# A change to a kernel

A Trainium2 kernel in Tile. Each change is traced through the code before it is run; then its result is given, and at the end why.

## The inputs

From the reference program:

~~~python
D_MODEL = 1024
BATCH = 1
SEQ = 256
DEPTH = 1
HEAD_DIM = 64
ATTN_HEADS = 8
ATTN_WIDTH = ATTN_HEADS * HEAD_DIM
ROPE_DIM = HEAD_DIM // 4
ROPE_THETA = 500000.0
DILATED_PATTERNS = ((128, 1), (512, 4), (2048, 16))
HG_HEADS = 4
HG_EXPAND = 128
HG_VDIM = 128
HG_KDIM = HG_HEADS * HG_EXPAND
HG_WIDTH = HG_HEADS * HG_VDIM
HG_CHUNK = 64
MIX_WIDTH = ATTN_WIDTH + HG_WIDTH
IN_SIZES = (ATTN_WIDTH, ATTN_WIDTH, ATTN_WIDTH, HG_KDIM, HG_KDIM, HG_WIDTH, HG_WIDTH)
IN_COLS = sum(IN_SIZES)
D_FF = 2816
EPS = 1e-6
NEG_INF = -1e30
DEPTH_2 = 2
CHUNK = 64
D_A = D_MODEL // 2
S5_H = 16
S5_G = D_A // S5_H
S5_P = 64
DT_MIN = 1e-3
DT_MAX = 1e-1
D_B = D_MODEL - D_A
POOL_WINDOWS = (2, 4, 8, 16)
POOL_GROUPS = len(POOL_WINDOWS)
POOL_C = D_B // POOL_GROUPS
SB_HEADS = 16
SB_HEAD_DIM = D_MODEL // SB_HEADS
SB_BLOCK = 128
N_EXPERTS = 16
N_EXPERT_GROUPS = 4
EXPERTS_PER_GROUP = N_EXPERTS // N_EXPERT_GROUPS
TOP_K = 2
D_EXPERT = 512
PLE_DIM = 256
LN_EPS = 1e-5
F32 = jnp.float32
def setup_inputs(seed=0):
    out = dict(first_inputs(seed))
    for name, value in second_inputs(seed + 1).items():
        if name != "x":
            out[name + "_2"] = value
    return out
def setup_inputs(seed=0):
    import zlib
    import numpy as np
    out = dict(_drawn_inputs(seed))
    spreads = {}
    factors = {'q_norm': 3.985,
     'k_norm': 4.227,
     's5_lambda_re_2': 64.0,
     's5_b_re_2': 3.438,
     'ffn2_norm': 3.438,
     's5_b_im_2': 6.584,
     's5_c_re_2': 2.778,
     's5_c_im_2': 3.234,
     'ln_ffn_g_2': 2.814,
     'ln_ffn_b_2': 2.954}
    for name, (base, spread) in spreads.items():
        noise = np.random.default_rng([zlib.crc32(name.encode()), seed]).standard_normal(out[name].shape)
        drawn = base * np.exp(spread * noise) if base else spread * noise
        out[name] = jnp.asarray(drawn.astype(out[name].dtype))
    for name, factor in factors.items():
        out[name] = (out[name] * factor).astype(out[name].dtype)
    return out
~~~

## The kernel

This version passes the check below. Parts that the changes do not touch are left out, as marked.

~~~python
from contextlib import ExitStack
import concourse.bass as bass
import concourse.tile as tile
from concourse import mybir
from concourse._compat import with_exitstack
F32 = mybir.dt.float32
F32R = mybir.dt.float32r
BF = mybir.dt.bfloat16
I32 = mybir.dt.int32
AF = mybir.ActivationFunctionType
OP = mybir.AluOpType
AX = mybir.AxisListType
P = 128
D = 1024
T = 256
DFF = 2816
NE = 16
DE = 512
CAP = 64
ALPHA = 4.0 ** 0.25
NEG = -1e30
C_ROPE, C_POOL, C_IOTA = 0, 32, 96
O_UNEG, O_LT, O_HG, O_LOW, O_CNT = 0, 128, 256, 384, 400
NCST, NONCE = 160, 784
V_HGO, V_PSC, V_LB0, V_LB1, V_D, V_LRE, V_LIM, V_LDT = 0, 1, 5, 9, 13, 17, 33, 49
V_G = 65
NVEC = 153
G_FFN1, G_MIX, G_FFN2 = 8, 9, 10
RING, RING3, H3 = 11, 13, 6
SPLIT = 832
PLE = (0, 0, 0, 2, 5, 8)
S5 = ("U0 U0 O0 U1 O0 O1 U1 O1 O2 V0 O2 V0 W0 W1 O3 V1 O3 V1 W2 W3 Y0 Y0 Y1 Y1 p0 p1 Y2 Y2 P4 Y3 Y3 G0 G1 "
      "P5 G2 G3 p2 p3 P6 L0 L1 L2 L3 P7 P0 P1")
MIX = ("q0 q0 q0 q0 q0 q1 q1 q1 q1 q1 A0 A1 A0 v0 A0 A1 v0 v0 v0 h0 A1 A0 h0 A0 h0 A1 A1 h0 f0 f0 A2 f0 "
       "f0 A2 d0 i0 A3 A2 A3 i0 A2 A2 A3 A3 A3 i0 i0 r0 g0 r0 r0 r0 g0 r0 g0 r0 g0 r0 P0 g0 P1 g0 P2 P3 "
       "P4 P5")
STICK = ("V0 V0 V0 V0 Q0 Q0 Q0 Q0 A0 Q1 Q1 A0 A1 Q1 A0 Q1 A1 A0 A1 A2 Q2 Q2 A1 A2 Q2 A3 A3 A2 Q2 A3 A2 A3 "
         "A4 V1 A5 V1 A4 V1 A4 V1 A5 A4 Q3 Q3 A5 Q3 Q3 A6 A5 P0 A7 P1 A6 P2 A6 P3 A7 A6 P4 A7 A7 P5")
@with_exitstack
def transformer_kernel(ctx: ExitStack, tc: tile.TileContext, A, out, stop=None):
    nc = tc.nc
    PE, V, S, G = nc.tensor, nc.vector, nc.scalar, nc.gpsimd
    cpool = ctx.enter_context(tc.tile_pool(name="cst", bufs=1))
    hpool = ctx.enter_context(tc.tile_pool(name="h", bufs=8))
    rpool = ctx.enter_context(tc.tile_pool(name="r", bufs=RING))
    xpool = ctx.enter_context(tc.tile_pool(name="x", bufs=4))
    qpool = ctx.enter_context(tc.tile_pool(name="q", bufs=9))
    mpool = ctx.enter_context(tc.tile_pool(name="m", bufs=1))
    spool = ctx.enter_context(tc.tile_pool(name="s", bufs=7))
    psum = ctx.enter_context(tc.tile_pool(name="ps", bufs=4, space=bass.MemoryType.PSUM))
    pacc = ctx.enter_context(tc.tile_pool(name="pa", bufs=4, space=bass.MemoryType.PSUM))
    def tl(pool, tag, cols, shape, dt, name, bufs=None):
# ... lines 53 to 56 left out
        t = pool.tile([P, cols], dt, tag=tag, name=name, bufs=bufs)
# ... lines 58 to 65 left out
    cur = {}
    def H(shape, dt=F32, name="h"):
        return tl(hpool, "h", 1024, shape, dt, name)
    def M(shape, dt=F32, name="m", wide=None):
        if wide is None and cur["both"]:
            cur["m_n"] = (cur.get("m_n", -1) + 1) % (H3 + RING3)
            wide = cur["m_n"] >= H3
        if wide:
            return tl(mpool, "r3", 1024, shape, dt, name, RING3)
        return tl(mpool, "m", 1024, shape, dt, name, H3)
    cur["both"] = True
    def X(shape, dt=F32, name="x"):
        return tl(xpool, "x", 1024, shape, dt, name)
    def XH(shape, dt=F32, name="xh"):
        return tl(xpool, "xh", 1024, shape, dt, name)
    def Q(shape, dt=F32, name="q"):
        return tl(qpool, "q", 512, shape, dt, name)
    def SM(shape, dt=F32, name="s"):
        return tl(spool, "s", 64, shape, dt, name)
    def PT(shape, name="pt"):
        return tl(psum, "t", 512, shape, F32, name)
    def PA(shape, name="pa"):
        return tl(pacc, "a", 512, shape, F32, name)
    LEAD_FIRST = [G,V,V,G]
    LEAD_MIX, LEAD_FFN, LEAD_S5, LEAD_STICK = [G, V, V, V], [G, V, V, V], [G, G, G, G], [G,G]
    LEND = [X, XH] * 4 + [H] * 4
    def fb(ap):
        return ap.bitcast(F32)
    first = XH([P], name="first")
    vec = cpool.tile([P, NVEC], F32, name="vec")
    cst = cpool.tile([P, NCST], F32, name="cst")
# ... lines 97 to 110 left out
    cm05 = cpool.tile([P, 4], F32, name="cm05")
    G.memset(cm05, -0.5)
    qkn = cpool.tile([P, 144], F32, name="qkn")
    hgm = cpool.tile([P, P], mybir.dt.uint8, name="hgm")
    low = cpool.tile([P, 16], mybir.dt.uint8, name="low")
    identr = cpool.tile([P, P], F32R, name="identr")
    ident = fb(identr)
    G.tensor_copy(identr, first)
    mone = cpool.tile([P, 1], F32R, name="mone")
    uneg = cpool.tile([P, P], F32R, name="uneg")
    oneb = cpool.tile([P, 1], BF, name="oneb")
    ltb = cpool.tile([P, P], BF, name="ltb")
    rw = cpool.tile([P, 8, NE], F32, name="rw")
    def late_constants():
        once = M([O_CNT], name="once")
        for i in (G.dma_start(once, A["once"][:, :O_CNT]), G.dma_start(cst, A["cst"]), G.dma_start(qkn, A["qkn"].to_broadcast([P, 144])),
                  G.dma_start(rw, A["router_w"])):
            after(i, cur["g"])
        G.tensor_copy(hgm, once[:, O_HG:O_HG + P])
        G.tensor_copy(low, once[:, O_LOW:O_LOW + 16])
        G.tensor_copy(uneg, once[:, O_UNEG:O_UNEG + P])
        G.memset(once[:, :1], -1.0)
        G.tensor_copy(mone, once[:, :1])
        G.memset(oneb, 1.0)
        G.tensor_copy(ltb, once[:, O_LT:O_LT + P])
    specs = []
    def rows(ap, r0, nr, c0, ncol):
        return ap[r0:r0 + nr * P, c0:c0 + ncol].rearrange("(k p) f -> p k f", p=P)
    def ffn_specs(n):
        w1, w3, w2 = A[n + "_w1"], A[n + "_w3"], A[n + "_w2"]
        for g in range(12):
            if g < 11:
                for w in (w1, w3):
                    for k in range(2):
                        specs.append(rows(w, k * 512, 4, g * 256, 256))
            if g > 0:
                for k in range(2):
                    specs.append(rows(w2, (g - 1) * 256 + k * P, 1, 0, 1024))
    def nat_specs(w, c0):
        for k in range(4):
            specs.append(rows(w, k * 256, 2, c0, 512))
    def tr_specs(w, c0):
        for k in range(2):
            specs.append(rows(w, k * 512, 4, c0, 256))
    def out_specs(w, nk=8):
        for k in range(nk):
            specs.append(rows(w, k * P, 1, 0, 1024))
# ... lines 158 to 176 left out
    def moe_specs(i):
        gate = [rows(A["ple_gate"][i], k * P, 1, 0, 1024) for k in range(8)]
        def up(w, p):
            for k in range(4):
                for e in (2 * p, 2 * p + 1):
                    specs.append(rows(A[w][i, e], k * 256, 2, 0, 512))
# ... lines 183 to 207 left out
    class Stream:
        def __init__(self):
            self.n, self.pos, self.tiles, self.loads = 0, 0, [], []
            self.ring, self.third, self.lent = 0, None, {}
        def slot(self, shape, name):
            if self.n in self.lent:
                return self.lent[self.n](shape, F32, name)
            self.ring += 1
            if self.third is not None and (self.ring - self.third - 1) % (RING + RING3) < RING3:
                return tl(mpool, "r3", 1024, shape, F32, name, RING3)
            return tl(rpool, "r", 1024, shape, F32, name)
        def depth(self):
            return RING + sum(n >= self.pos for n in self.lent) + (0 if self.third is None else RING3)
        def ahead(self, n):
            while self.n < min(len(specs), self.pos + n):
                ap = specs[self.n]
                t = self.slot([ap.shape[1], ap.shape[2]], f"w{self.n}")
                self.loads.append(nc.sync.dma_start(t, ap))
                self.tiles.append(t)
                self.n += 1
        def widen(self):
            self.third = self.ring
            cur["both"] = False
        def lend(self, slots, skip=0):
            self.lent.update((self.n + skip + i, slot) for i, slot in enumerate(slots))
            self.ahead(self.depth() - 1)
        def next(self):
            self.pos += 1
            self.ahead(1 if self.n < self.pos else 0)
            t = self.tiles[self.pos - 1]
            self.ahead(self.depth() - 1)
            return t
    W = Stream()
    def wsplit(eng=V):
        t = W.next()
        sh = list(t.shape[1:])
        hi, lo = XH(sh, F32R, "whi"), X(sh, F32R, "wlo")
        a = S.activation(hi, t, AF.Copy)
        if cur.get("lead_act"):
            behind = cur["lead_act"].pop(0)
            if behind:
                after(a, behind)
        if cur.get("lead"):
            eng = cur["lead"].pop(0)
            i = eng.tensor_tensor(lo, t, fb(hi), op=OP.subtract)
            if eng is V:
                after(i, cur["hold"])
            if eng is G:
                if "pow" in cur:
                    after(i, cur["pow"])
                cur["g"] = i
            return hi, lo
        i = eng.tensor_tensor(lo, t, fb(hi), op=OP.subtract)
        if eng is V and "hold" in cur:
            after(i, cur["hold"])
        return hi, lo
    def after(i, j):
        tc.add_manual_dep(i.ins, j.ins.name, mybir.DependencyInfo(
            mybir.DependencyClass.NoSync, mybir.DependencyReason.DATA), reason="order")
    def tables(name):
        i = S.preload_act_table_set(name)
        if "act" in cur:
            after(i, cur["act"])
    def split_to(hi, lo, src, scale=1.0):
        cur["act"] = S.activation(hi, src, AF.Copy if isinstance(scale, float) else AF.Identity, scale=scale)
        if isinstance(scale, float) and scale == 1.0:
            return V.tensor_tensor(lo, src, fb(hi), op=OP.subtract)
        return V.scalar_tensor_tensor(lo, src, scale, fb(hi), op0=OP.mult, op1=OP.subtract)
    def mm3(o, lh, ll, rh, rl, start, stop):
        PE.matmul(o, lh, rh, start=start, stop=False)
        PE.matmul(o, lh, rl, start=False, stop=False)
        PE.matmul(o, ll, rh, start=False, stop=stop)
    def mm(o, l, r, start=True, stop=True, **kw):
        PE.matmul(o, l, r, start=start, stop=stop, **kw)
    def rpow(o, i, eps):
        n = i.shape[-1]
        t = SM([n], name="rp")
        V.tensor_scalar(t, i, eps, None, op0=OP.add)
        cur["pow"] = G.tensor_tensor(o, t, cm05[:, :n], op=OP.pow)
    def rpow_wide(o, i, eps):
        x, t = SM([i.shape[-1]], name="rx"), SM([i.shape[-1]], name="rt")
        V.tensor_scalar(x, i, eps, None, op0=OP.add)
        S.activation(o, x, AF.Ln)
        S.activation(o, o, AF.Exp, scale=-0.5)
        V.tensor_tensor(t, o, o, op=OP.mult)
        V.scalar_tensor_tensor(t, t, -0.5, x, op0=OP.mult, op1=OP.mult)
        V.scalar_tensor_tensor(o, t, 1.5, o, op0=OP.add, op1=OP.mult)
    def transposed(src, name="xT"):
        hi = [H([4, T], F32R, name + "h") for _ in range(2)]
        lo = [H([4, T], F32R, name + "l") for _ in range(2)]
        for i in range(2):
            for kk in range(2):
                p = PT([4, P], name=name + "p")
                s = src[i][kk] if isinstance(src[i], list) else src[i][:, kk * 512:(kk + 1) * 512]
                for k in range(4):
                    PE.transpose(p[:, k, :], s[:, k * P:(k + 1) * P], ident)
                tk = slice(i * P, (i + 1) * P)
                cur["lo"] = split_to(hi[kk][:, :, tk], lo[kk][:, :, tk], p)
        return ([hi[k // 4][:, k % 4, :] for k in range(8)], [lo[k // 4][:, k % 4, :] for k in range(8)])
    def gains(row, n, behind=None):
        cur["gains"] = [H([D], name="gain") for _ in range(n)]
        for r in range(n):
            i = (nc.sync if behind else G).dma_start(cur["gains"][r], A["ln"][row + r:row + r + 1, :].to_broadcast([P, D]))
            if behind:
                after(i, behind)
    def rms_T(x, before=None):
        w = cur["gains"] if len(cur["gains"]) == 2 else [cur["gains"][0][:, j * 512:(j + 1) * 512] for j in range(2)]
        xn = [[Q([512], name="xn") for _ in range(2)] for _ in range(2)]
        for i in range(2):
# ... lines 317 to 333 left out
        xh, xl = rms_T(x, before)
# ... lines 335 to 340 left out
        acc = [[PA([512], name="yacc") for _ in range(2)] for _ in range(2)]
        def second(*groups):
            ws = [(g, hh, hl, k) + wsplit() for g, hh, hl in groups for k in range(2)]
            for i in range(2):
                c = slice(i * P, (i + 1) * P)
                order = [(w, j) for w in ws for j in range(2)]
                for (g, hh, hl, k, wh, wl), j in order:
                        d = slice(j * 512, (j + 1) * 512)
                        mm3(acc[i][j], hh[:, k, c], hl[:, k, c], wh[:, 0, d], wl[:, 0, d],
                            g == 0 and k == 0, g == 10 and k == 1)
# ... lines 351 to 374 left out
        def finish(i):
            for j in range(2):
                c = slice(j * 512, (j + 1) * 512)
                V.scalar_tensor_tensor(x[i][:, c], acc[i][j], 0.5, x[i][:, c], op0=OP.mult, op1=OP.add)
        return finish
    def natural_units(xh, xl):
        ps = [PA([512], name="nat") for _ in range(2)]
        for kk in range(4):
            wh, wl = wsplit()
            for k2 in range(2):
                k = kk * 2 + k2
                for i in range(2):
                    c = slice(i * P, (i + 1) * P)
                    mm3(ps[i], xh[k][:, c], xl[k][:, c], wh[:, k2, :], wl[:, k2, :], k == 0, k == 7)
            if kk < 3:
                yield
        return ps
    def transp_units(xh, xl):
        ws = [wsplit() for _ in range(2)]
        p = PA([2, T], name="tr")
        for sub in range(2):
            c = slice(sub * P, (sub + 1) * P)
            for k in range(8):
                wh, wl = ws[k // 4]
                mm3(p[:, sub, :], wh[:, k % 4, c], wl[:, k % 4, c], xh[k], xl[k], k == 0, k == 7)
            if sub == 0:
                yield
        return p
    def run(program, parts):
        gens = {}
        for n in program.split():
            if n not in gens:
                gens[n] = parts[n[0]](int(n[1]))
            next(gens[n], None)
        for n, g in gens.items():
            for _ in g:
                assert False, n
    def whole(units):
        try:
            while True:
                next(units)
        except StopIteration as e:
            return e.value
    def natural(xh, xl):
        return whole(natural_units(xh, xl))
    def transp(xh, xl):
        return whole(transp_units(xh, xl))
    class Project:
        def __init__(self, n=8):
            self.acc = [[PA([512], name="oacc") for _ in range(2)] for _ in range(2)]
            self.k, self.n = 0, n
        def add(self, *chunks):
            ws = [wsplit() for _ in chunks]
            for i in range(2):
                order = [(n, j) for n in range(len(chunks)) for j in range(2)]
                for n, j in order:
                        mh, ml = chunks[n]
                        c = slice(j * 512, (j + 1) * 512)
                        k = self.k + n
                        mm3(self.acc[i][j], mh[:, i * P:(i + 1) * P], ml[:, i * P:(i + 1) * P],
                            ws[n][0][:, 0, c], ws[n][1][:, 0, c], k == 0, k == self.n - 1)
            self.k += len(chunks)
        def finish(self, x, scale):
            def f(i):
                for j in range(2):
                    c = slice(j * 512, (j + 1) * 512)
                    V.scalar_tensor_tensor(x[i][:, c], x[i][:, c], scale, self.acc[i][j], op0=OP.mult, op1=OP.add)
                return x[i][:, :512], x[i][:, 512:]
            return f
    def project_out(chunks, x, scale, last=3):
        pr = Project(len(chunks))
        for c in chunks[:-last]:
            pr.add(c)
        pr.add(*chunks[-last:])
        return pr.finish(x, scale)
    def mixer(x, before):
        xh, xl = rms_T(x, before)
# ... lines 452 to 456 left out
        chunks = [(mh[k // 4][:, k % 4, :], ml[k // 4][:, k % 4, :]) for k in range(8)]
# ... lines 458 to 506 left out
        hi = M([2, 512], name="hi")
        def values(d):
            def f(c):
                ps = yield from natural_units(xh, xl)
                for i in range(2):
                    S.copy(d[:, i, :], ps[i])
            return f
# ... lines 514 to 561 left out
        def queries(_):
            for g in range(2):
                p = yield from transp_units(xh, xl)
                S.copy(hq[:, 2 * g:2 * g + 2, :], p)
                if g == 0:
                    yield
        def gates(_):
            for g in range(2):
                p = yield from transp_units(xh, xl)
                cur["act"] = S.activation(a[:, 2 * g:2 * g + 2, :], p, AF.Sigmoid)
                if g == 0:
                    yield
# ... lines 574 to 661 left out
        def project(k):
            if not pj:
                pj.append(Project())
            pj[0].add(*(chunks[j] for j in ((k,) if k < 5 else (5, 6, 7))))
            yield
# ... lines 667 to 669 left out
    def cmul(orr, oi, ar, ai, br, bi, tmp, eng=None):
        e = eng or V
        e.tensor_tensor(tmp[0], ar, br, op=OP.mult)
        e.tensor_tensor(tmp[1], ai, bi, op=OP.mult)
        e.tensor_tensor(orr, tmp[0], tmp[1], op=OP.subtract)
        e.tensor_tensor(tmp[0], ar, bi, op=OP.mult)
        e.tensor_tensor(tmp[1], ai, br, op=OP.mult)
        return e.tensor_tensor(oi, tmp[0], tmp[1], op=OP.add)
    def s5_prep(pr):
        z = M([28, 16], name="s5z", wide=True)
        lre, lim = vec[:, V_LRE:V_LRE + 16], vec[:, V_LIM:V_LIM + 16]
        dt, mag, ang, sn, cs, half = (z[:, n, :] for n in range(6))
# ... lines 682 to 687 left out
        def bcast(q):
            return q[:, :, None].to_broadcast([P, 16, 32])
# ... lines 690 to 722 left out
        def powers():
            cmul(*pw[1], lbr, lbi, lbr, lbi, t, G)
            cmul(*pw[2], *pw[1], lbr, lbi, t, G)
            cmul(*pw[3], *pw[1], *pw[1], t, G)
            G.tensor_tensor(r4, mag, mag, op=OP.mult)
            G.tensor_tensor(r4, r4, r4, op=OP.mult)
            cmul(*un[0], cs, sn, cs, sn, t, G)
            cmul(*un[1], *un[0], *un[0], t, G)
# ... lines 731 to 743 left out
                        G.tensor_copy(pr["ws"][o][:, ri, :, 3 - n, :], cur_[ri][:, 4 * o:4 * o + 4, :])
# ... lines 745 to 771 left out
        def outputs():
            pr["cy"] = [M([2, 16, 32], name="cy", wide=n < 2) for n in range(4)]
            c = pr["bc"][1]
            for n in range(4):
                tmp = M([2, 16, 32], name="ctmp", wide=True)
                tmp = [tmp[:, 0], tmp[:, 1]]
                cy = pr["cy"][n]
                cmul(cy[:, 0], cy[:, 1], c[:, 0], c[:, 1], bcast(pw[n][0]), bcast(pw[n][1]), tmp, G)
                V.tensor_scalar(cy[:, 1], cy[:, 1], -1.0, None, op0=OP.mult)
        def tables():
            E = pr["E"] = [M([16, 64], name="er", wide=True), M([16, 64], name="ei", wide=True)]
# ... lines 783 to 801 left out
    def s5_pool(x, pr, before):
        for i in range(2):
            before(i)
        xh, xl = transposed(x)
# ... lines 806 to 873 left out
        def inputs(c):
            p = yield from transp_units(xh, xl)
            S.copy(us[:, c], p)
            uT.append(us[:, c])
        def pool_inputs(c):
            p = yield from transp_units(xh, xl)
            vT.append(Q([2, T], name="vT"))
            S.copy(vT[c], p)
        mh = [H([4, T], F32R, "mh") for _ in range(2)]
        ml = [H([4, T], F32R, "ml") for _ in range(2)]
        yh, yl = [H([4, T], F32R, n) for n in ("yh", "yl")]
        def pool(g):
            p = PT([T], name="pool")
            mm(p, pw[:, g, :], pooled[g])
            split_to(mh[1][:, g, :], ml[1][:, g, :], p, vec[:, V_PSC + g:V_PSC + g + 1])
            yield
        def gelu(o):
            y = yg[o // 2][:, o % 2, :]
            S.activation(y, y, AF.Gelu_apprx_tanh)
            split_to(yh[:, o, :], yl[:, o, :], y)
            yield
# ... lines 895 to 909 left out
        def project(n):
            if not po:
                po.append(Project())
            po[0].add(*((mh[k // 4][:, (k % 4), :], ml[k // 4][:, (k % 4), :]) for k in ((n,) if n != 1 else (1, 2, 3))))
            yield
        run(S5, {"U": inputs, "V": pool_inputs, "O": octet, "W": windows, "Y": output, "p": pool, "G": gelu, "L": glu,
                 "P": project})
        return po[0].finish(x, ALPHA)
    def ln_stats(halves, eps):
        st = SM([2, 6], name="bst")
        mv = SM([2], name="bmv")
        r = SM([2], name="brs")
        for j in range(2):
            cur["bn"] = V.bn_stats(st[:, j, :], halves[j])
        V.bn_aggr(mv, st.rearrange("p a b -> p (a b)"))
        rpow(r[:, 0:1], mv[:, 1:2], eps)
        cur["hold"] = V.scalar_tensor_tensor(r[:, 1:2], mv[:, 0:1], -1.0, r[:, 0:1], op0=OP.mult, op1=OP.mult)
        return r[:, 0:1], r[:, 1:2], mv[:, 0:1]
    def column(row, k):
        return vec[:, V_G + 8 * row + k:V_G + 8 * row + k + 1]
    def layer_norm_T(x, before, row, eps, then=None):
        qs, hi, lo = [[], []], [], []
        def allocate():
            hi.extend(H([4, T], F32R, "xTh") for _ in range(2))
            lo.extend(H([4, T], F32R, "xTl") for _ in range(2))
        def split(i):
            tk = slice(i * P, (i + 1) * P)
            for kk in range(2):
                split_to(hi[kk][:, :, tk], lo[kk][:, :, tk], qs[i][kk])
        def chunks():
            return ([hi[k // 4][:, k % 4, :] for k in range(8)], [lo[k // 4][:, k % 4, :] for k in range(8)])
        def later():
            allocate()
            split(0)
            split(1)
            return chunks()
        if not then:
            allocate()
        for i in range(2):
            halves = before(i)
            r, m, _ = ln_stats(halves, eps)
            cur["z"] = S.activation(x[i][:, :512], halves[0], AF.Identity, scale=r, bias=m)
            cur["zv"] = V.tensor_scalar(x[i][:, 512:], halves[1], r, m, op0=OP.mult, op1=OP.add)
        for i in range(2):
            if then:
                then(-1 - i, qs)
            for kk in range(2):
                p = PT([4, P], name="xTp")
                for k in range(4):
                    cur["xTp"] = PE.transpose(p[:, k, :], x[i][:, (4 * kk + k) * P:(4 * kk + k + 1) * P], ident)
                q = Q([4, P], name="xTq")
                qs[i].append(q)
                for k in range(4):
                    g, b = column(row, 4 * kk + k), column(row + 1, 4 * kk + k)
                    if kk and not (then and i == 0):
                        a = V.tensor_scalar(q[:, k, :], p[:, k, :], g, b, op0=OP.mult, op1=OP.add)
                        if not then:
                            cur["hold"] = a
                    else:
                        cur["q"] = S.activation(q[:, k, :], p[:, k, :], AF.Identity, scale=g, bias=b)
            if then:
                then(i, qs)
            else:
                split(i)
        if then:
            then(2, qs)
            return later
        return chunks()
    def layer_norm_out(before, eps):
        g, b = cur["gains"]
# ... lines 980 to 982 left out
        for i in range(2):
# ... lines 984 to 993 left out
            nc.sync.dma_start(out[i * P:(i + 1) * P, SPLIT:], o[i][:, SPLIT:])
    def onehot(rk, q):
        oh = Q([2, 4 * CAP], F32R, "oh")
        iota = cst[:, C_IOTA:C_IOTA + CAP][:, None, :].to_broadcast([P, 4, CAP])
        for t in range(2):
            V.tensor_tensor(oh[:, t, :].rearrange("p (e s) -> p e s", s=CAP), iota,
                            rk[:, t, 4 * q:4 * q + 4, None].to_broadcast([P, 4, CAP]), op=OP.is_equal)
        return oh
    def router(p, parts):
# ... lines 1003 to 1012 left out
        def better(v, n):
            ge, gt = Q([n, 4, 4], name="ge"), Q([n, 4, 4], name="gt")
            a, b = v[:, :, None, :].to_broadcast([P, n, 4, 4]), v[:, :, :, None].to_broadcast([P, n, 4, 4])
            V.tensor_tensor(ge, a, b, op=OP.is_ge)
            V.tensor_tensor(gt, a, b, op=OP.is_gt)
            V.copy_predicated(ge.rearrange("p n a b -> p n (a b)"), low[:, None, :].to_broadcast([P, n, 16]),
                              gt.rearrange("p n a b -> p n (a b)"))
            c = SM([n, 4], name="better")
            V.tensor_reduce(c.rearrange("p n a -> p (n a)"), ge.rearrange("p n a b -> p (n a) b"), axis=AX.X, op=OP.add)
            return c
# ... lines 1023 to 1026 left out
        V.tensor_scalar(one, one, 0.5, None, op0=OP.is_lt)
        ob = spool.tile([P, 2, NE], BF, tag="ob", name="ob", bufs=2)
# ... lines 1029 to 1032 left out
        mm(pk[:, 0, :], ltb, ob[:, 0, :])
        mm(pk[:, 1, :], oneb.to_broadcast([P, P]), ob[:, 0, :], stop=False)
        mm(pk[:, 1, :], ltb, ob[:, 1, :], start=False)
        mm(pk[:, 2, :], oneb.to_broadcast([P, P]), ob[:, 0, :], stop=False)
        cur["rank"] = PE.matmul(pk[:, 2, :], oneb.to_broadcast([P, P]), ob[:, 1, :], start=False, stop=True)
        parts.pop(0)("score", "rank")
        rk = SM([2, NE], name="rank")
        big = SM([2, NE], name="big")
        V.tensor_scalar(big, ob, 1.0, -1000.0, op0=OP.subtract, op1=OP.mult)
        V.tensor_tensor(rk, big, pk[:, 0:2, :], op=OP.add)
        oh = [onehot(rk, 0)]
        cn = SM([1], name="cn")
        V.tensor_reduce(cn, pk[:, 2, :], axis=AX.X, op=OP.max)
        ci = spool.tile([P, 1], I32, tag="ci", name="ci", bufs=2)
        V.tensor_copy(ci, cn)
        V.tensor_tensor(sc, sc, ob, op=OP.mult)
        ws = SM([2], name="wsum")
        V.tensor_reduce(ws, sc, axis=AX.X, op=OP.add)
        V.reciprocal(ws, ws)
        V.tensor_tensor(sc, sc, ws[:, :, None].to_broadcast([P, 2, NE]), op=OP.mult)
        late = SM([2, NE], name="late")
        V.tensor_scalar(late, rk, float(CAP), None, op0=OP.is_ge)
        V.scalar_tensor_tensor(late, late, 1.0 / ALPHA, sc, op0=OP.mult, op1=OP.mult)
        return oh, rk, sc, late, ci
    def slots_T(oh, sc, p):
        t_ = PT([T + NE], name="ohTp")
        for t in range(2):
            PE.transpose(t_[:, t * P:(t + 1) * P], fb(oh[p // 2])[:, t, p % 2 * P:(p % 2 + 1) * P], ident)
        for t in range(2):
            mm(t_[:, T:], fb(oh[p // 2])[:, t, p % 2 * P:(p % 2 + 1) * P], sc[:, t, :],
               start=t == 0, stop=t == 1)
        o, g = Q([T], F32R, "ohT"), SM([1], name="sgate")
        S.copy(o, t_[:, :T])
        for h in range(2):
            r, e = slice(h * 64, (h + 1) * 64), T + 2 * p + h
            V.tensor_scalar(g[r, :], t_[r, e:e + 1], 1.0 / ALPHA, None, op0=OP.mult)
        return o, g
    def ple_projection(i, pro):
        pt = Q([2, T], name="pT")
        S.dma_start(pt, A["pT"][:, i])
        pj = [W.next() for _ in range(2)]
        def part(t, j):
            def f(act, pe=None):
                c = slice(j * 512, (j + 1) * 512)
                p = PA([512], name="pro")
                for k in range(2):
                    a = PE.matmul(p, pt[:, k, t * P:(t + 1) * P], pj[k][:, 0, c], start=k == 0, stop=k == 1)
                    if pe:
                        after(a, cur[pe])
                a = S.activation(pro[t][:, c], p, AF.Copy, scale=1.0 / ALPHA)
                after(a, cur[act])
            return f
        return [part(t, j) for t in range(2) for j in range(2)]
    def moe_layer(i, x, before, row, eps, next_gains):
        pro = [M([D], name="pro") for _ in range(2)]
        nh = [M([D], F32R, "nh") for _ in range(2)]
        nl = [M([D], F32R, "nl") for _ in range(2)]
        parts = ple_projection(i, pro)
        xg = {}
        def gather(q, oh):
            xs = [H([4, T], name="xg") for _ in range(2)]
            for k2 in range(4):
                p = PT([2, T], name="xgp")
                for s in range(2):
                    k = 2 * k2 + s
                    for n, (t, src) in enumerate(((0, nh), (0, nl), (1, nh), (1, nl))):
                        mm(p[:, s, :], src[t][:, k * P:(k + 1) * P],
                           oh[q][:, t, :],
                           start=n == 0, stop=n == 3)
                for s in range(2):
                    k = 2 * k2 + s
                    o, g, b = xs[k // 4][:, k % 4, :], column(row, k), column(row + 1, k)
                    if s:
                        cur["xgv"] = V.tensor_scalar(o, p[:, s, :], g, b, op0=OP.mult, op1=OP.add)
                    else:
                        cur["xga"] = S.activation(o, p[:, s, :], AF.Identity, scale=g, bias=b)
            for k in range(8):
                xg[q, k] = xs[k // 4][:, k % 4, :]
        lg, routed = PA([2, NE], name="lg"), []
        def then(t, qs):
# ... lines 1113 to 1118 left out
            elif t == 1:
                for u in range(2):
                    for k in range(8):
                        cur["lg"] = PE.matmul(lg[:, u, :], qs[u][k // 4][:, k % 4, :], rw[:, k, :],
                                              start=k == 0, stop=k == 7)
                        if u == 0 and k == 0:
                            after(cur["lg"], cur["xTp"])
                after(V.tensor_tensor(nl[0], x[0], fb(nh[0]), op=OP.subtract), cur["zv"])
                after(S.copy(nh[1], x[1]), cur["q"])
                G.tensor_tensor(nl[1], x[1], fb(nh[1]), op=OP.subtract)
            elif t == 2:
                routed.extend(router(lg, parts))
                W.lend(LEND)
                gather(0, routed[0])
                W.lend([H, H])
                W.lend([X,XH]*2, 18)
        xT = layer_norm_T(x, before, row, eps, then)
        oh, rk, sc, late, ci = routed
        def up(p, h, chunks=range(4)):
            for kk in chunks:
                ws = [W.next() for _ in range(2)]
                for k2 in range(2):
                    k = 2 * kk + k2
                    for e in range(2):
                        c = (p % 2) * P + e * 64
                        mm(h[e * 64:(e + 1) * 64, :], xg[p // 2, k][:, c:c + 64], ws[e][:, k2, :],
                           start=k == 0, stop=k == 7)
        def hidden(h1, h3):
            s = Q([512], name="es")
            S.activation(s, h1, AF.Silu)
            V.tensor_tensor(s, s, h3, op=OP.mult)
            return s
        def hidden_T(s):
            ht = PT([4, P], name="ehT")
            for f in range(4):
                PE.transpose(ht[:, f, :], s[:, f * P:(f + 1) * P], ident)
            hT = Q([4, P], name="ehTs")
            S.copy(hT, ht)
            return hT
        def down(p, hT, sg):
            ys = [PT([512], name="ey") for _ in range(2)]
            for f in range(4):
                ws = [W.next() for _ in range(2)]
                for j in range(2):
                    for e in range(2):
                        mm(ys[j][e * 64:(e + 1) * 64, :], hT[:, f, e * 64:(e + 1) * 64],
                           ws[e][:, 0, j * 512:(j + 1) * 512], start=f == 0, stop=f == 3)
            y = [(Q([512], F32R, "yh"), Q([512], F32R, "yl")) for _ in range(2)]
            for j in range(2):
                split_to(*y[j], ys[j], sg)
            return y
        def combine(p, y, o):
            skip = dict(skip_group_check=True) if p >= last else {}
            for t in range(2):
                o_ = o[:, t * P:(t + 1) * P]
                cs = [PT([512], name="early") for _ in range(2)] if p < last else comb[t]
                for j in range(2):
                    mm(cs[j], o_, y[j][0], start=p <= last, stop=False, **skip)
                for j in range(2):
                    mm(cs[j], o_, y[j][1], start=False, stop=p < last or p == 7, **skip)
                    if p < last:
                        d = slice(j * 512, (j + 1) * 512)
                        if p == 0:
                            V.tensor_copy(x[t][:, d], cs[j])
                        else:
                            V.tensor_tensor(x[t][:, d], x[t][:, d], cs[j], op=OP.add)
        last = len(PLE) - 3
        acc = [[PA([512], name="gacc") for _ in range(2)] for _ in range(2)]
        def gate(k):
            wh, wl = wsplit(G)
            for t in range(2):
                for j in range(2):
                    c = slice(j * 512, (j + 1) * 512)
                    tk = slice(t * P, (t + 1) * P)
                    mm3(acc[t][j], xTh[k][:, tk], xTl[k][:, tk], wh[:, 0, c], wl[:, 0, c], k == 0, k == 7)
        h1, h3 = PT([512], name="h1"), PT([512], name="h3")
        up(0, h1)
        up(0, h3)
        s = hidden(h1, h3)
        for p in range(8):
            if p == 4:
                v = nc.values_load(ci[0:1, 0:1], min_val=0, max_val=T)
                with tc.If(v > CAP):
                    overflow(i, x, nh, nl, late, row)
            if p < 7:
                h1 = PT([512], name="h1")
                up(p + 1, h1, (0, 1))
            hT = hidden_T(s)
            if p < 7:
                up(p + 1, h1, (2, 3))
            o, sg = slots_T(oh, sc, p)
            if p == 7:
                gains(*next_gains, W.loads[W.pos + 7])
            y = down(p, hT, sg)
            if p == 0:
                xTh, xTl = xT()
            if p <= last:
                for k in range(*PLE[p + 1:p + 3]):
                    gate(k)
            if p == last:
                for t in range(2):
                    for j in range(2):
                        c = slice(j * 512, (j + 1) * 512)
                        g = Q([512], name="pg")
                        S.activation(g, acc[t][j], AF.Sigmoid)
                        V.tensor_tensor(g, g, pro[t][:, c], op=OP.mult)
                        V.tensor_tensor(x[t][:, c], x[t][:, c], g, op=OP.add)
                comb = [[PA([512], name="comb") for _ in range(2)] for _ in range(2)]
            if p < 7:
                h3 = PT([512], name="h3")
                up(p + 1, h3)
                s = hidden(h1, h3)
                if p % 2 == 0 and p < 6:
                    oh.append(onehot(rk, p // 2 + 1))
                    gather(p // 2 + 1, oh)
            if p == 0:
                x[:] = [H([D], name="acc") for _ in range(2)]
            combine(p, y, o)
            if p == last:
                for t in range(2):
                    tk = slice(t * P, (t + 1) * P)
                    for k in range(8):
                        for t_ in (xTh, xTl):
                            mm(comb[t][k // 4][:, k % 4 * P:(k % 4 + 1) * P], t_[k][:, tk], identr,
                               start=False, stop=False, skip_group_check=True)
            if p == 6:
                for t in range(2):
                    xs = XH([D], F32R, "acch"), X([D], F32R, "accl")
                    split_to(*xs, x[t])
                    for part in xs:
                        for j in range(2):
                            mm(comb[t][j], identr, part[:, j * 512:(j + 1) * 512], start=False, stop=False,
                               skip_group_check=True)
        return lambda t: comb[t]
    def overflow(i, x, nh, nl, late, row):
        xf = [XH([D], name="of") for _ in range(2)]
        for t in range(2):
            V.tensor_tensor(xf[t], fb(nh[t]), fb(nl[t]), op=OP.add)
        xT = [XH([4, T], name="ofT") for _ in range(2)]
        for k in range(8):
            p = PT([2, P], name="ofp")
            for t in range(2):
                PE.transpose(p[:, t, :], xf[t][:, k * P:(k + 1) * P], ident)
            S.activation(xT[k // 4][:, k % 4, :], p.rearrange("p a b -> p (a b)"), AF.Identity,
                         scale=column(row, k), bias=column(row + 1, k))
        for e in range(NE):
            hT = X([4, T], name="ofh")
            for f2 in range(2):
                hs = []
                for w in ("moe_w1", "moe_w3"):
                    p = PT([2, T], name="ofh")
                    ws = [X([4, T], name="ofw") for _ in range(2)]
                    for k in range(2):
                        nc.sync.dma_start(ws[k], rows(A[w][i, e], k * 512, 4, f2 * 256, 256))
                    for s in range(2):
                        for k in range(8):
                            mm(p[:, s, :], ws[k // 4][:, k % 4, s * P:(s + 1) * P], xT[k // 4][:, k % 4, :],
                               start=k == 0, stop=k == 7)
                    hs.append(p)
                h = hT[:, 2 * f2:2 * f2 + 2, :]
                S.activation(h, hs[0], AF.Silu)
                V.tensor_tensor(h, h, hs[1], op=OP.mult)
            w2 = [x_([D], name="of2") for x_ in (X, X, XH, XH)]
            for f in range(4):
                nc.sync.dma_start(w2[f], A["moe_w2"][i, e, f * P:(f + 1) * P, :])
            for t in range(2):
                ys = [PT([512], name="ofy") for _ in range(2)]
                for f in range(4):
                    for j in range(2):
                        mm(ys[j], hT[:, f, t * P:(t + 1) * P], w2[f][:, j * 512:(j + 1) * 512],
                           start=f == 0, stop=f == 3)
                for j in range(2):
                    c = slice(j * 512, (j + 1) * 512)
                    V.scalar_tensor_tensor(x[t][:, c], ys[j], late[:, t, e:e + 1], x[t][:, c],
                                           op0=OP.mult, op1=OP.add)
    def stick(x, before, row, eps):
        xh, xl = layer_norm_T(x, before, row, eps)
# ... lines 1296 to 1304 left out
        oh, ol = {}, {}
        def values(c):
            ps = yield from natural_units(xh, xl)
            for t in range(2):
                S.copy(av[t][:, c * 512:(c + 1) * 512], ps[t])
        def queries(c):
            p = yield from transp_units(xh, xl)
            S.activation(qT[c // 2][:, 2 * (c % 2):2 * (c % 2) + 2, :], p, AF.Copy, scale=0.125)
            yield
            p = yield from transp_units(xh, xl)
            S.copy(kT[c // 2][:, 2 * (c % 2):2 * (c % 2) + 2, :], p)
        pr_ = []
        def project(k):
            if not pr_:
                pr_.append(Project(8))
            ks = (k,) if k < 5 else (5, 6, 7)
            pr_[0].add(*((oh[j // 4][:, j % 4, :], ol[j // 4][:, j % 4, :]) for j in ks))
            yield
# ... lines 1323 to 1335 left out
            def causal(t):
                G.affine_select(t[:, 0:3:2, :], t[:, 0:3:2, :], pattern=[[0, 2], [1, P]], base=0,
                                channel_multiplier=-1, compare_op=OP.is_gt, fill=0.0)
# ... lines 1339 to 1365 left out
    def dump(x):
        for i in range(2):
            nc.sync.dma_start(out[i * P:(i + 1) * P, :], x[i])
    W.ahead(RING)
    def both(f):
        f(0)
        f(1)
        dump(xt)
# ... lines 1374 to 1395 left out
    tk = np.arange(T)[None, :]
# ... lines 1397 to 1431 left out
    def put(c, m):
        v[:, c:c + m.shape[0]] = m.T
# ... lines 1434 to 1460 left out
def kernel(**inputs):
# ... lines 1462 to 1467 left out
    for name, a in _arrays({k: _np.asarray(v) for k, v in inputs.items()}).items():
        arrays[f"in_{name}"] = a
        aps[name] = nc.dram_tensor(f"in_{name}", a.shape, mybir.dt.from_np(a.dtype), kind="ExternalInput").ap()
    o = nc.dram_tensor("out_0", (T, D), F32, kind="ExternalOutput").ap()
# ... lines 1472 to 1476 left out
~~~

## The check

Each version is built for the chip and then run in the instruction-level simulator with its race detector on. The run must end, and the outputs must be finite and agree with the reference within bounds. A version can fail by a data race, a semaphore race, a deadlock, NaN or inf, wrong values, a read of memory that it has not written, or a refusal by the build. The simulator fills memory that was never written with NaN and refuses most reads of bytes that still belong to an earlier tile. Tile gives a tile its slot at its first write; tiles of one tag take their slots in the order in which the code first writes them, while other ready work may be reordered; a deadlock over slots is found when the kernel is built.

## Change 1, to the kernel above

~~~diff
--- before.py
+++ after.py
@@ -273,12 +273,17 @@
         if isinstance(scale, float) and scale == 1.0:
             return V.tensor_tensor(lo, src, fb(hi), op=OP.subtract)
         return V.scalar_tensor_tensor(lo, src, scale, fb(hi), op0=OP.mult, op1=OP.subtract)
+    def pinned(i):
+        if "pin" in cur:
+            if cur["pin"] is not None:
+                after(i, cur["pin"])
+            cur["pin"] = i
     def mm3(o, lh, ll, rh, rl, start, stop):
-        PE.matmul(o, lh, rh, start=start, stop=False)
-        PE.matmul(o, lh, rl, start=False, stop=False)
-        PE.matmul(o, ll, rh, start=False, stop=stop)
+        pinned(PE.matmul(o, lh, rh, start=start, stop=False))
+        pinned(PE.matmul(o, lh, rl, start=False, stop=False))
+        pinned(PE.matmul(o, ll, rh, start=False, stop=stop))
     def mm(o, l, r, start=True, stop=True, **kw):
-        PE.matmul(o, l, r, start=start, stop=stop, **kw)
+        pinned(PE.matmul(o, l, r, start=start, stop=stop, **kw))
     def rpow(o, i, eps):
         n = i.shape[-1]
         t = SM([n], name="rp")
@@ -942,7 +947,7 @@
             allocate()
             split(0)
             split(1)
-            return chunks()
+            return chunks(), (hi, lo)
         if not then:
             allocate()
         for i in range(2):
@@ -1057,7 +1062,7 @@
     def slots_T(oh, sc, p):
         t_ = PT([T + NE], name="ohTp")
         for t in range(2):
-            PE.transpose(t_[:, t * P:(t + 1) * P], fb(oh[p // 2])[:, t, p % 2 * P:(p % 2 + 1) * P], ident)
+            pinned(PE.transpose(t_[:, t * P:(t + 1) * P], fb(oh[p // 2])[:, t, p % 2 * P:(p % 2 + 1) * P], ident))
         for t in range(2):
             mm(t_[:, T:], fb(oh[p // 2])[:, t, p % 2 * P:(p % 2 + 1) * P], sc[:, t, :],
                start=t == 0, stop=t == 1)
@@ -1151,37 +1156,49 @@
         def hidden_T(s):
             ht = PT([4, P], name="ehT")
             for f in range(4):
-                PE.transpose(ht[:, f, :], s[:, f * P:(f + 1) * P], ident)
+                pinned(PE.transpose(ht[:, f, :], s[:, f * P:(f + 1) * P], ident))
             hT = Q([4, P], name="ehTs")
             S.copy(hT, ht)
             return hT
         def down(p, hT, sg):
             ys = [PT([512], name="ey") for _ in range(2)]
-            for f in range(4):
-                ws = [W.next() for _ in range(2)]
+            y = [(Q([512], F32R, "yh"), Q([512], F32R, "yl")) for _ in range(2)]
+            def part(f, j, ws):
+                for e in range(2):
+                    mm(ys[j][e * 64:(e + 1) * 64, :], hT[:, f, e * 64:(e + 1) * 64],
+                       ws[e][:, 0, j * 512:(j + 1) * 512], start=f == 0, stop=f == 3)
+            if p < 7:
+                for f in range(4):
+                    ws = [W.next() for _ in range(2)]
+                    for j in range(2):
+                        part(f, j, ws)
                 for j in range(2):
-                    for e in range(2):
-                        mm(ys[j][e * 64:(e + 1) * 64, :], hT[:, f, e * 64:(e + 1) * 64],
-                           ws[e][:, 0, j * 512:(j + 1) * 512], start=f == 0, stop=f == 3)
-            y = [(Q([512], F32R, "yh"), Q([512], F32R, "yl")) for _ in range(2)]
-            for j in range(2):
-                split_to(*y[j], ys[j], sg)
+                    split_to(*y[j], ys[j], sg)
+            else:
+                wf = [[W.next() for _ in range(2)] for _ in range(4)]
+                for j in range(2):
+                    for f in range(4):
+                        part(f, j, wf[f])
+                    split_to(*y[j], ys[j], sg)
             return y
         def combine(p, y, o):
-            skip = dict(skip_group_check=True) if p >= last else {}
-            for t in range(2):
-                o_ = o[:, t * P:(t + 1) * P]
-                cs = [PT([512], name="early") for _ in range(2)] if p < last else comb[t]
-                for j in range(2):
-                    mm(cs[j], o_, y[j][0], start=p <= last, stop=False, **skip)
-                for j in range(2):
-                    mm(cs[j], o_, y[j][1], start=False, stop=p < last or p == 7, **skip)
-                    if p < last:
+            if p < last:
+                for t in range(2):
+                    cs = [PT([512], name="early") for _ in range(2)]
+                    for n in range(2):
+                        for j in range(2):
+                            mm(cs[j], o[:, t * P:(t + 1) * P], y[j][n], start=n == 0, stop=n == 1)
+                    for j in range(2):
                         d = slice(j * 512, (j + 1) * 512)
                         if p == 0:
                             V.tensor_copy(x[t][:, d], cs[j])
                         else:
                             V.tensor_tensor(x[t][:, d], x[t][:, d], cs[j], op=OP.add)
+            else:
+                for j, t in ((j, t) for j in range(2) for t in range(2)):
+                    for n in range(2):
+                        mm(comb[t][j], o[:, t * P:(t + 1) * P], y[j][n], start=p == last and n == 0,
+                           stop=p == 7 and n == 1, skip_group_check=True)
         last = len(PLE) - 3
         acc = [[PA([512], name="gacc") for _ in range(2)] for _ in range(2)]
         def gate(k):
@@ -1191,64 +1208,83 @@
                     c = slice(j * 512, (j + 1) * 512)
                     tk = slice(t * P, (t + 1) * P)
                     mm3(acc[t][j], xTh[k][:, tk], xTl[k][:, tk], wh[:, 0, c], wl[:, 0, c], k == 0, k == 7)
+        def embedding():
+            for t in range(2):
+                for j in range(2):
+                    c = slice(j * 512, (j + 1) * 512)
+                    g = Q([512], name="pg")
+                    S.activation(g, acc[t][j], AF.Sigmoid)
+                    V.tensor_tensor(g, g, pro[t][:, c], op=OP.mult)
+                    V.tensor_tensor(x[t][:, c], x[t][:, c], g, op=OP.add)
+        def residual():
+            for kk in range(2):
+                yT = [Q([2, T], name="yT") for _ in range(2)]
+                for n in range(2):
+                    c = slice(2 * n, 2 * n + 2)
+                    V.tensor_tensor(yT[n], fb(whole_h[kk])[:, c], fb(whole_l[kk])[:, c], op=OP.add)
+                for t in range(2):
+                    pn = PT([4, P], name="yn")
+                    for k in range(4):
+                        pinned(PE.transpose(pn[:, k, :], yT[k // 2][:, k % 2, t * P:(t + 1) * P], ident))
+                    d = slice(kk * 512, (kk + 1) * 512)
+                    V.tensor_tensor(x[t][:, d], x[t][:, d], pn.rearrange("p a b -> p (a b)"), op=OP.add)
+        def collect():
+            for t in range(2):
+                xs = XH([D], F32R, "acch"), X([D], F32R, "accl")
+                split_to(*xs, x[t])
+                for part in xs:
+                    for j in range(2):
+                        mm(comb[t][j], identr, part[:, j * 512:(j + 1) * 512], start=False, stop=False,
+                           skip_group_check=True)
+        cur["pin"] = None
         h1, h3 = PT([512], name="h1"), PT([512], name="h3")
         up(0, h1)
         up(0, h3)
         s = hidden(h1, h3)
+        y = o = None
         for p in range(8):
             if p == 4:
+                del cur["pin"]
                 v = nc.values_load(ci[0:1, 0:1], min_val=0, max_val=T)
                 with tc.If(v > CAP):
                     overflow(i, x, nh, nl, late, row)
-            if p < 7:
+                cur["pin"] = None
+            if p == 0:
                 h1 = PT([512], name="h1")
-                up(p + 1, h1, (0, 1))
+                up(1, h1)
+            if p % 2 and p < 7:
+                oh.append(onehot(rk, (p + 1) // 2))
+                gather((p + 1) // 2, oh)
+            if p == 1:
+                x[:] = [H([D], name="acc") for _ in range(2)]
+            if p == last + 1:
+                residual()
+                comb = [[PA([512], name="comb") for _ in range(2)] for _ in range(2)]
+            if p > 0:
+                combine(p - 1, y, o)
+            if p == 7:
+                collect()
             hT = hidden_T(s)
-            if p < 7:
-                up(p + 1, h1, (2, 3))
             o, sg = slots_T(oh, sc, p)
+            if 0 < p < 7:
+                h1 = PT([512], name="h1")
+                up(p + 1, h1)
             if p == 7:
                 gains(*next_gains, W.loads[W.pos + 7])
             y = down(p, hT, sg)
             if p == 0:
-                xTh, xTl = xT()
+                (xTh, xTl), (whole_h, whole_l) = xT()
             if p <= last:
                 for k in range(*PLE[p + 1:p + 3]):
                     gate(k)
             if p == last:
-                for t in range(2):
-                    for j in range(2):
-                        c = slice(j * 512, (j + 1) * 512)
-                        g = Q([512], name="pg")
-                        S.activation(g, acc[t][j], AF.Sigmoid)
-                        V.tensor_tensor(g, g, pro[t][:, c], op=OP.mult)
-                        V.tensor_tensor(x[t][:, c], x[t][:, c], g, op=OP.add)
-                comb = [[PA([512], name="comb") for _ in range(2)] for _ in range(2)]
+                embedding()
             if p < 7:
                 h3 = PT([512], name="h3")
                 up(p + 1, h3)
                 s = hidden(h1, h3)
-                if p % 2 == 0 and p < 6:
-                    oh.append(onehot(rk, p // 2 + 1))
-                    gather(p // 2 + 1, oh)
-            if p == 0:
-                x[:] = [H([D], name="acc") for _ in range(2)]
-            combine(p, y, o)
-            if p == last:
-                for t in range(2):
-                    tk = slice(t * P, (t + 1) * P)
-                    for k in range(8):
-                        for t_ in (xTh, xTl):
-                            mm(comb[t][k // 4][:, k % 4 * P:(k % 4 + 1) * P], t_[k][:, tk], identr,
-                               start=False, stop=False, skip_group_check=True)
-            if p == 6:
-                for t in range(2):
-                    xs = XH([D], F32R, "acch"), X([D], F32R, "accl")
-                    split_to(*xs, x[t])
-                    for part in xs:
-                        for j in range(2):
-                            mm(comb[t][j], identr, part[:, j * 512:(j + 1) * 512], start=False, stop=False,
-                               skip_group_check=True)
+        combine(7, y, o)
+        del cur["pin"]
         return lambda t: comb[t]
     def overflow(i, x, nh, nl, late, row):
         xf = [XH([D], name="of") for _ in range(2)]
~~~

### Trace

1. The hunks in order:
   - `pinned` chains each `mm3`/`mm` matmul to the one before it with a NoSync edge while `"pin" in cur`.
   - `later` also returns `(hi, lo)` (tag h).
   - `slots_T` and `hidden_T` pin their transposes (tag t).
   - `down` is unchanged in order for p<7; for p=7 it takes eight stream tiles first, then runs j outer, f inner.
   - `combine` is split at `last`, with a new matmul order (tags t, a).
   - `embedding`, `residual` (tags q, t) and `collect` (tags xh, x) become functions. `residual` replaces the `identr` matmuls into `comb`.
   - The main loop defers `combine(p)` to p+1, moves the gathers to the top of odd p, and allocates `comb` at p=4.

2. Constants: `PLE` has six entries, so `last` = 3. Gates are p=1: 0,1; p=2: 2,3,4; p=3: 5,6,7. Neither list changes.

3. Does the stream still hand out the right weights, given that the specs are not edited? Old order per p: `up(p+1,h1)` chunks 0-1 then 2-3 (8 tiles), `down(p)` (8), gates, `up(p+1,h3)` (8). New order: p=0 `up(1,h1)`, `down(0)`, no gates, `up(1,h3)`; p=3 `up(4,h1)`, `down(3)`, gates 5-7, `up(4,h3)`; p=7 `down(7)` alone, where `wf` takes (f0,e0),(f0,e1),(f1,e0)... as before. The order is identical, so `W.pos` at `gains` is the same too. `moe_specs` is partly left out, but no consumption order changed.

4. Index check on gathers. Old: after p=0,2,4, q = 1,2,3. New: top of p=1,3,5, q = `(p+1)//2` = 1,2,3. First users are `up(2,h1)` at p=1, `up(4,h1)` at p=3, `up(6,h1)` at p=5, each after its gather. `slots_T(1)` reads `oh[0]`, `slots_T(2)` reads `oh[1]`: present.

5. Can eight held tiles in `down(7)` block? Each `next()` calls `ahead`, whose DMAs want slots of tiles whose readers come later in the code. Those readers depend only on the weights already loaded, `hT` and `ys`, not on the new DMAs. The j=1 matmuls wait for no result of `split_to(*y[0])`. The DMAs simply start once the readers finish.

6. Does the rigid PE order close a circle over tag q (9 slots)? The hard place is p=0, where the four `xTq` tiles live until `xT()`. Live: qs 4, oh0, s0, hT0, o0 = 8. After `hidden_T`, s0 goes; after `down(0)`, hT0 goes. y0 then fills to qs 4 + oh0 + o0 + 3 = 9, and the last `yl` waits for a qs tile. That needs the splits in `later`, which need four h slots. Up to six h slots may hold lent weights, some of them possibly consumed only by `up(1,h3)`. That block is pinned after `down(0)` and asks only for its PT.

7. PT then: h1, ys0, ys1, h3 = 4, since ehT and ohTp were copied out. So `up(1,h3)` runs, h frees, the splits run, qs frees, `yl` is written, then s1 and oh1. Live: oh0, o0, y0×4, s1, oh1 = 8. `gather(1)` gets its PT when `hidden` has read h1 and h3. `combine(0)` then frees five. No cycle.

8. Tag q later. p=3 top: oh1, o2, y2×4, s3, oh2 = 8. p=3 embedding: oh2, o3, y3×4 = 6, plus `pg` tiles that V and S drain alone. p=4 residual: oh2, o3, y3×4, s4 = 7, plus `yT` 2 = 9, exactly full. The second kk needs the first pair released; its readers are transposes ahead of `combine(3)` in the pin order, and these need only PT slots. p=5: oh2, o4, y4×4, s5, oh3 = 8.

9. Tag h (8): xT 4, xg1 2, acc 2 = 8; xg0's slots are free by then, last read by `up(1,h3)` before `gather(1)`. At p=3 xg2 takes xg1's, last read by `up(3,h3)`. xT is now held until residual at p=4, and the next h request is xg3 at p=5. The first write of acc is `V.tensor_copy(x[t][:, d], cs[j])` in `combine(0)`, after `x[:]` at p=1. Nothing between reads the new x.

10. Tag a (4): `gacc` is read by `embedding()` at p=3; `comb` is first written by `combine(3)` at p=4, so four slots suffice. `overflow` runs between, with no PT held over the If: h1 and h3 were read by `hidden`, ys by the splits.

11. `comb` flags: per (j,t), p=3 n=0 has `start=True` over a full bank, all others False, and p=7 n=1 stops. The Trainium skill's PSUM page says such a start clears bits for that bank only; each `comb` tile owns a bank, so no other sum is lost. `collect` falls between `combine(6)` and `combine(7)`, with `start=False`. For p<3 each `cs` pair goes start, stop, then V reads.

12. Is the residual the same number? Old: `comb[t]` gained hi and lo of chunk k, transposed through `identr`, at columns k*128. New: `yT[n]` = hi+lo of chunks 2n, 2n+1 of half kk; the transpose of `yT[k // 2][:, k % 2, t*P...]` lands at kk*512 + k*128. Same place. `x` then holds it before `collect` splits it at p=7. The overflow terms, `pro` and combines 0-2 are also in `x` by then, each exactly once. Combines 3-7 go to `comb` once each.

13. Operand legality: `V.tensor_tensor` takes two SBUF inputs for `yT`, and one SBUF plus one PSUM for the x add, within the PSUM page's single PSUM tensor input. The transpose is fp32 into fp32 PSUM with `ident`, as in `transposed`.

14. Pins around the If: `del cur["pin"]` precedes it, so matmuls in `overflow` take no edge; None restarts the chain. The final `del` follows `combine(7)`. `gather(0)` and `router` run before the chain starts. Edges point backwards in code on a single engine.

15. Tags x and xh: `collect` moved from the end of p=6 to p=7 with no `W.next()` or `wsplit` between, so first-write order is kept.

16. Weighing: no printed line gives a fault. The riskiest access is `yT` at p=4 with all nine q slots taken, closed by the transposes standing before `combine(3)`. Next is the last `yl` at p=0, closed by `up(1,h3)` needing nothing of y0. The remaining doubt is a slot deadlock under the fixed PE order. A pass is forecast.

Verdict before the run: it passes the check (chance of passing: 85 in 100).

### Result

The version passed the check. It also gave the right result on a Trainium2 chip.

## Why change 1 passed

A near version deadlocked:

~~~text
DeadlockException: Deadlock detected!
Tile w244_6899 (needed by I-6900, InstDMACopy from kernel.py::225) is waiting for a slot of tag 'xh' of pool 'x' (bufs=4); all of that tag's slots are held by w212_6755, w214_6759, w216_6763, w218_6767.
Tile xg_6942 (needed by I-6953, InstActivation from kernel.py::1113) is waiting for a slot of tag 'h' of pool 'h' (bufs=8); all of that tag's slots are held by w219_6769, w220_6771, w221_6773, w222_6775, w223_6823, w224_6825, xg_6777, xg_6778.
Tile xgp_6977 (needed by I-6978, InstMatmult from kernel.py::286) is waiting for a slot of tag 't' of pool 'ps' (bufs=4); all of that tag's slots are held by h1_6908, xgp_6944, xgp_6955, xgp_6966.
[cut]
~~~

From that version to this one:

~~~diff
--- before.py
+++ after.py
@@ -1250,10 +1250,10 @@
                     overflow(i, x, nh, nl, late, row)
                 cur["pin"] = None
-            if p < 7:
+            if p == 0:
                 h1 = PT([512], name="h1")
-                up(p + 1, h1)
-            if p % 2 == 0 and p < 6:
-                oh.append(onehot(rk, p // 2 + 1))
-                gather(p // 2 + 1, oh)
+                up(1, h1)
+            if p % 2 and p < 7:
+                oh.append(onehot(rk, (p + 1) // 2))
+                gather((p + 1) // 2, oh)
             if p == 1:
                 x[:] = [H([D], name="acc") for _ in range(2)]
@@ -1267,4 +1267,7 @@
             hT = hidden_T(s)
             o, sg = slots_T(oh, sc, p)
+            if 0 < p < 7:
+                h1 = PT([512], name="h1")
+                up(p + 1, h1)
             if p == 7:
                 gains(*next_gains, W.loads[W.pos + 7])
~~~

The tightest place is the fixed PE order around `gather(1)`. `pinned` chains the matmuls in code order, so `gather(1)` may stand only where its two `xg` tiles can get slots of tag h (8).

In the near version `gather(p // 2 + 1, oh)` ran at p=0, straight after `up(1, h1)` and ahead of `down(0)`. The message lists all eight h slots as w219 to w224, the lent weights, plus two `xg` tiles of gather 0. With `depth()` at 24 and `lend` filling from w211, `up(1, h1)` would end at w211, `down(0)` would read w212 to w219 and `up(1, h3)` w220 to w227. This count is inferred, but it agrees with w212 being the oldest xh holder. The old `xg` tiles also wait for `up(1, h3)`. Both reader blocks were pinned behind the gather, whose `xgp` tiles could not be evacuated without a new `xg` slot: a cycle.

In this version `if p % 2 and p < 7:` moves the gather to p=1. By then `down(0)` and `up(1, h3)` have read those weights and gather 0's tiles. The rule comes from the code's pin chain and the message.

The trace in hindsight. Step 9 decided it: xg0 is "last read by `up(1,h3)` before `gather(1)`", the relation the near version broke. Step 6 had already named the six h slots of lent weights, and step 7 let `up(1,h3)` run without anything of y0. Recounts agree: tag q reaches 9 at p=0 and at the p=4 residual, and tag h reaches 8 with xT 4, xg1 2 and acc 2. The pass settles the slot-deadlock doubt of step 16 for both. Step 3 leaned on `moe_specs`, partly left out, but needed only that consumption order is unchanged.

To carry over. When a change pins an engine's instructions into code order and moves a block that needs new slots, list who holds that tag there, prefetched weights lent from it included, and check that enough of the holders for the block's new slots have their last readers earlier in the pinned order.
